# A change to a kernel

A Trainium2 kernel in Tile for eight cores. Each change is traced through the code before it is run; then its result is given, and at the end why.

## The inputs

From the reference program:

~~~python
D_MODEL = 1024
BATCH = 1
SEQ = 1024
DEPTH = 1
CTX_LEN = 256
GRID_W = 64
A_CHUNK = 2 * GRID_W
A_WIDTH = D_MODEL
A_GROUPS = 8
A_GROUP_DIM = A_WIDTH // A_GROUPS
GLA_HEADS = 4
GLA_DK = D_MODEL // 2
GLA_DV = D_MODEL
GLA_HEAD_K = GLA_DK // GLA_HEADS
GLA_HEAD_V = GLA_DV // GLA_HEADS
GLA_GATE_RANK = 16
GLA_TAU = 16.0
GLA_CHUNK = 64
N_EXPERTS = 16
N_EXPERT_GROUPS = 4
EXPERTS_PER_GROUP = N_EXPERTS // N_EXPERT_GROUPS
TOP_K = 2
D_EXPERT = 3 * D_MODEL // 2
MOE_BLOCK = 128
EPS = 1e-6
IN_SIZES = (2 * A_WIDTH, GLA_DK, GLA_DK, GLA_DV, GLA_DV, GLA_GATE_RANK, GLA_GATE_RANK, 2 * D_MODEL)
IN_COLS = sum(IN_SIZES)
kernel_name = "hybrid_gmlp_gla_moe_diffusion_block"
_drawn_inputs = setup_float32
def setup_float32(seed: int = 0) -> dict:
    key = jax.random.key(0)
    ks = iter(jax.random.split(key, 32))
    nrm = lambda shape, std: jax.random.normal(next(ks), shape, jnp.float32) * std
    L = DEPTH
    return {
        "x": nrm((BATCH, SEQ, D_MODEL), 1.0),
        "c": nrm((BATCH, D_MODEL), 1.0),
        "ctx": nrm((BATCH, CTX_LEN, D_MODEL), 1.0),
        "c_ctx": nrm((D_MODEL,), 1.0),
        "w_mod": nrm((L, D_MODEL, 6 * D_MODEL), 0.5 * D_MODEL ** -0.5),
        "b_mod": nrm((L, 6 * D_MODEL), 0.01),
        "g_norm1": 1.0 + nrm((L, D_MODEL), 0.01),
        "g_norm2": 1.0 + nrm((L, D_MODEL), 0.01),
        "w_in": nrm((L, D_MODEL, IN_COLS), D_MODEL ** -0.5),
        "w_gate2": nrm((L, 2, GLA_GATE_RANK, GLA_DK), GLA_GATE_RANK ** -0.5),
        "b_gate2": nrm((L, 2, GLA_DK), 0.1),
        "gla_norm_g": 1.0 + nrm((L, GLA_DV), 0.01),
        "sgu_ln_g": 1.0 + nrm((L, A_WIDTH), 0.01),
        "sgu_ln_b": nrm((L, A_WIDTH), 0.01),
        "sgu_w": nrm((L, A_GROUPS, A_CHUNK, A_CHUNK), A_CHUNK ** -0.5),
        "sgu_b": 1.0 + nrm((L, A_GROUPS, A_CHUNK), 0.01),
        "w_branch_a": nrm((L, A_WIDTH, D_MODEL), A_WIDTH ** -0.5),
        "w_branch_b": nrm((L, GLA_DV, D_MODEL), GLA_DV ** -0.5),
        "b_branch": nrm((L, 2 * D_MODEL), 0.01),
        "w_out": nrm((L, D_MODEL, D_MODEL), D_MODEL ** -0.5),
        "w_router": nrm((D_MODEL, N_EXPERTS), D_MODEL ** -0.5),
        "b_router": nrm((N_EXPERTS,), 0.01),
        "w_exp_gate": nrm((L, N_EXPERTS, D_MODEL, D_EXPERT), D_MODEL ** -0.5),
        "w_exp_up": nrm((L, N_EXPERTS, D_MODEL, D_EXPERT), D_MODEL ** -0.5),
        "w_exp_down": nrm((L, N_EXPERTS, D_EXPERT, D_MODEL), D_EXPERT ** -0.5),
        "g_final": 1.0 + nrm((D_MODEL,), 0.01),
    }
def setup_float32(seed=0):
    import zlib
    import numpy as np
    out = dict(_drawn_inputs(seed))
    spreads = {}
    factors = {'ctx': 3.81,
     'c_ctx': 5.384,
     'g_norm1': 5.775,
     'g_norm2': 18.203,
     'b_gate2': 4.632,
     'gla_norm_g': 99.708,
     'sgu_ln_g': 94.17,
     'sgu_ln_b': 92.332,
     'sgu_b': 64.0,
     'b_branch': 28.855,
     'b_router': 33.769,
     'g_final': 168.021}
    for name, (base, spread) in spreads.items():
        noise = np.random.default_rng([zlib.crc32(name.encode()), seed]).standard_normal(out[name].shape)
        drawn = base * np.exp(spread * noise) if base else spread * noise
        out[name] = __import__('jax').numpy.asarray(drawn.astype(out[name].dtype))
    for name, factor in factors.items():
        out[name] = (out[name] * factor).astype(out[name].dtype)
    return out
def setup_inputs():
    return {k: jnp.asarray(v).astype(jnp.bfloat16) for k, v in setup_float32(0).items()}
~~~

## The kernel

This version passes the check below. Parts that the changes do not touch are left out, as marked.

~~~python
import math
from concourse import mybir
import concourse.bass as bass
from concourse.kernels.custom_comms.mesh import (
    tile_mesh_allgather_device,
    tile_mesh_alltoall_device,
)
BF = mybir.dt.bfloat16
F32 = mybir.dt.float32
I32 = mybir.dt.int32
U32 = mybir.dt.uint32
ALU = mybir.AluOpType
ACTF = mybir.ActivationFunctionType
AXL = mybir.AxisListType
AX = ("core_a", "core_b", "hbm")
RG = [list(range(8))]
EPS = 1e-6
CAP = 192
OV = 64
K = 1024
def input_shard_spec():
    return {
        "x": (None, AX, None),
        "ctx": (None, AX, None),
        "gla_norm_g": (None, AX),
        "w_exp_gate": (None, AX, None, None),
        "w_exp_up": (None, AX, None, None),
        "w_exp_down": (None, AX, None, None),
    }
def kernel(tc, ins, outs):
    nc = tc.nc
    V, S, G, T, SY = nc.vector, nc.scalar, nc.gpsimd, nc.tensor, nc.sync
# ... lines 33 to 35 left out
    dp = tc.tile_pool(name="dram", bufs=1, space=bass.MemoryType.DRAM)
    with sp as sp, bp as bp, pp as pp, dp as dp:
        cnt = [0]
        def small(shape, dt=F32, name=None):
            cnt[0] += 1
            return sp.tile(shape, dt, name=name or f"sm{cnt[0]}")
        def big(shape, dt, off, name):
            return bp.tile(shape, dt, offset=int(off * K), name=name)
        def ps(shape, dt=F32):
            cnt[0] += 1
            return pp.tile(shape, dt, name=f"ps{cnt[0]}", tag="ps")
        def rsqrt(out, src, eps=EPS, steps=3):
            shp = [src.shape[0], src.shape[1]]
            v, t = small(shp), small(shp)
            V.tensor_scalar(v[:], src, eps, None, op0=ALU.add)
            yi = out.bitcast(I32)
            V.tensor_scalar(yi, v[:].bitcast(I32), 1, None, op0=ALU.logical_shift_right)
            V.tensor_scalar(yi, yi, -1.0, float(0x5F3759DF), op0=ALU.mult, op1=ALU.add)
            V.tensor_scalar(v[:], v[:], -0.5, None, op0=ALU.mult)
            for _ in range(steps):
                V.tensor_tensor(t[:], out, out, op=ALU.mult)
                V.tensor_tensor(t[:], t[:], v[:], op=ALU.mult)
                V.scalar_tensor_tensor(out, t[:], 1.5, out, op0=ALU.add, op1=ALU.mult)
        def ag(out, in_, stream=None):
            tile_mesh_allgather_device(tc, out, in_, "R p f -> S p R f", replica_groups=RG, stream=stream)
        def split(hi, lo, src):
            S.copy(hi, src)
            V.tensor_tensor(lo, src, hi, op=ALU.subtract)
        def acc(out, pairs, first=True, last=True):
            n = len(pairs)
            for i, (l, r) in enumerate(pairs):
                T.matmul(out, lhsT=l, rhs=r, start=(first and i == 0), stop=(last and i == n - 1))
# ... lines 68 to 70 left out
        hd = pid // 2
        warm = small([128, 3])
        V.memset(warm[:], 0.0)
        S.activation(warm[:, 2:3], warm[:, 2:3], ACTF.Exp)
        cvec = small([128, 2, 8], BF)
        SY.dma_start(out=cvec[:, 0], in_=ins["c"][0].rearrange("(p k) -> p k", k=8))
# ... lines 77 to 79 left out
        S.dma_start(out=rows[0:8], in_=ins["g_norm1"][0].rearrange("(r p) -> r p", p=128))
# ... lines 81 to 86 left out
        S.dma_start(out=xt[:], in_=ins["x"][0])
        S.dma_start(out=ct[:], in_=ins["ctx"][0])
        S.dma_start(out=rows[8:16], in_=ins["g_norm2"][0].rearrange("(r p) -> r p", p=128))
        S.dma_start(out=rows[16:24], in_=ins["g_final"].rearrange("(r p) -> r p", p=128))
        S.dma_start(out=rows[32:33], in_=ins["gla_norm_g"][0].rearrange("(r p) -> r p", p=128))
# ... lines 92 to 102 left out
        def wcols(dst, c0):
            SY.dma_start(out=dst, in_=wi[:, :, bass.ds(c0, 128)])
        wcols(winK[:], hd * 128 + 2560)
        wcols(winVV[:, 0], pid * 128 + 3072)
        def load_mod2():
            for m in range(2, 6):
                SY.dma_start(out=wmod[:, m], in_=wm[:, :, bass.ds(pid * 128 + 1024 * m, 128)])
# ... lines 110 to 117 left out
        G.affine_select(out=ident[:], in_=ones[:], pattern=[[1, 128]], compare_op=ALU.is_equal, fill=0.0, base=0, channel_multiplier=-1)
# ... lines 119 to 123 left out
        G.affine_select(out=mask[:, 0], in_=ones[:], pattern=[[1, 128]], compare_op=ALU.is_ge, fill=0.0, base=0, channel_multiplier=-1)
        G.memset(mask[0:64, 0, 64:128], 0.0)
        G.affine_select(out=mask[:, 1], in_=ones[:], pattern=[[-1, 128]], compare_op=ALU.is_ge, fill=0.0, base=0, channel_multiplier=1)
        G.memset(mask[64:128, 1, 0:64], 0.0)
        tri = small([128, 128], BF, "tri")
        G.affine_select(out=tri[:], in_=ones[:], pattern=[[1, 128]], compare_op=ALU.is_ge, fill=0.0, base=-1, channel_multiplier=-1)
# ... lines 130 to 156 left out
        th = small([128, 2, 8])
        S.activation(th[:], cvec[:], ACTF.Exp, scale=-1.0)
        V.tensor_scalar(th[:], th[:], 1.0, None, op0=ALU.add)
        V.reciprocal(th[:], th[:])
# ... lines 161 to 169 left out
        def modpart(m0, m1):
            n = m1 - m0
            pm = ps([128, n, 4])
            for m in range(m0, m1):
                for k in range(8):
                    T.matmul(pm[:, m - m0], lhsT=wmod[:, m, k], rhs=sc[:, k], start=(k == 0), stop=(k == 7))
            mine = small([128, n, 2], F32)
            V.tensor_tensor(mine[:], pm[:, :, 0:2], vec[:, 24 + m0 : 24 + m1].unsqueeze(2).broadcast_to([128, n, 2]), op=ALU.add)
            V.tensor_tensor(mine[:], mine[:], pm[:, :, 2:4], op=ALU.add)
            mv_ = small([128, 8, n, 2], F32)
            ag(mv_[:].rearrange("p r a b -> p r (a b)"), mine[:].rearrange("p a b -> p (a b)"))
            return mv_
# ... lines 182 to 187 left out
        for (src, n, col) in own:
            S.activation(junk[:n], src[:], ACTF.Square, accum_out=ss[:n, col : col + 1])
        V.tensor_scalar(ss[:], ss[:], 1.0 / 1024, None, op0=ALU.mult)
        rr = small([128, 2])
# ... lines 192 to 206 left out
        A = small([128, 8, 2])
# ... lines 208 to 223 left out
        for k in range(8):
            S.activation(hsx[:, 0, k], xr[0][:, k], ACTF.Identity, scale=A[:, k, 0:1], bias=mod1[:, k, 0, 0:1])
        ag(hx_hi[:].rearrange("p r k t -> p r (k t)"), hsx[:, 0].rearrange("p k t -> p (k t)"), stream="b")
        for k in range(8):
            V.tensor_scalar(h32[:, k], xr[0][:, k], A[:, k, 0:1], mod1[:, k, 0, 0:1], op0=ALU.mult, op1=ALU.add)
        V.tensor_tensor(hsx[:, 1], h32[:], hsx[:, 0], op=ALU.subtract)
        KA = [(k, a) for k in range(8) for a in range(2)]
        plr = ps([32, 160])
        acc(plr[:, 0:128], [(wlr[:, k], hsx[:, a, k]) for k, a in KA])
        acc(plr[:, 128:160], [(wlr[:, k], hsc[:, k, a]) for k, a in KA])
        lro = small([64, 160], BF, "lro")
        V.tensor_copy(lro[0:32], plr[:])
# ... lines 236 to 239 left out
        C_U, C_R, C_GB, C_GA = winU, winB2[:, 0], winB2[:, 1], winB2[:, 2]
# ... lines 241 to 246 left out
        def wload(nm, off):
            w = big([128, 8, 1024], BF, off, nm)
            for j in range(4):
                SY.dma_start(
                    out=w[:, 2 * j : 2 * j + 2],
                    in_=ins[nm][0].rearrange("(k p) f -> p k f", p=128)[:, 2 * j : 2 * j + 2],
                )
            return w
        def eload(nm_, e, off):
            n = 12 if nm_ == "w_exp_down" else 8
            w = big([128, n, 12288 // n], BF, off, f"{nm_}{e}")
            src = ins[nm_][0, e].rearrange("(k p) f -> p k f", p=128)
            for j in range(0, n, 2):
                SY.dma_start(out=w[:, j : j + 2], in_=src[:, j : j + 2])
            return w
# ... lines 262 to 274 left out
        gate0 = eload("w_exp_gate", 0, 118)
        dn = {}
        def load_dn(e, i, off, n=4):
            w = big([128, n, 1024], BF, off, f"down{e}{i}")
            src = ins["w_exp_down"][0, e].rearrange("(k p) f -> p k f", p=128)
            for j in range(0, n, 2):
                SY.dma_start(out=w[:, j : j + 2], in_=src[:, 4 * i + j : 4 * i + j + 2])
            for j in range(n):
                dn[e, 4 * i + j] = w[:, j]
        qT = big([128, 1024], F32, 60, "qT")
        kT = big([128, 1280], F32, 64, "kT")
# ... lines 286 to 289 left out
        def half(a, h, k):
            return hT[a][:, 4 * h : 4 * h + 4, k]
        for a2 in range(2):
            V.tensor_copy(hTc[:, :, a2].rearrange("p k r t -> p r k t"), hcx[:, :, :, a2])
        pkc = ps([128, 256])
        acc(pkc[:], [(winK[:, k], hTc[:, k, a2].rearrange("p r t -> p (r t)")) for k, a2 in KA])
        S.copy(kT[:, 0:256], pkc[:])
        for j in range(2):
            p = ps([128, 128])
            acc(p[:], [(hTc[:, k, a, 4 * j : 4 * j + 4].rearrange("p r t -> p (r t)"), winVV[:, 0, k]) for k, a in KA])
            S.copy(v[:, j], p[:])
        pkq = [ps([128, 512]) for _ in range(4)]
        for a in range(2):
            for i, p in enumerate(pkq):
                pass
                acc(p[:], [((winK, winQ)[i // 2][:, k], half(a, i % 2, k)) for k in range(8)], first=(a == 0), last=(a == 1))
        for i, p in enumerate(pkq):
            if i < 2:
# ... lines 308 to 314 left out
        for d in range(2):
            bg = vec[:, 33 + d : 34 + d]
            for j, (t0, n) in enumerate(((0, 256), (256, 512), (768, 512))):
                p = ps([128, 512])
                rhs = lrA[:, :, 128:160] if j == 0 else lrA[:, 4 * j - 4 : 4 * j, 0:128]
                T.matmul(p[:, :n], lhsT=wg2[:, d], rhs=rhs, start=True, stop=True)
                S.activation(a0[:, d, t0 : t0 + n], p[:, :n], ACTF.Abs, bias=bg)
                V.tensor_scalar(zm[:, d, t0 : t0 + n], p[:, :n], bg, 0.0, op0=ALU.add, op1=ALU.min)
        S.activation(a0[:], a0[:], ACTF.Exp, scale=-1.0)
        for d in range(2):
            S.activation(a0[:, d], a0[:, d], ACTF.Ln, bias=1.0)
        b = big([128, 2, 1280], F32, 74, "b")
        for d in range(2):
# ... lines 328 to 336 left out
        for d in range(2):
            last = 63 if d == 0 else 0
            S.activation(dl[:, d], b[:, d].rearrange("p (n c) -> p n c", c=64)[:, :, last], ACTF.Exp, scale=1.0 / 16)
            S.activation(ki[:, d], b[:, d], ACTF.Exp, scale=-1.0 / 16)
            S.activation(qi[:, d], b[:, d, 256:], ACTF.Exp, scale=1.0 / 16, bias=qb[:])
            V.tensor_tensor(ki[:, d], kT[:], ki[:, d], op=ALU.mult)
            V.tensor_tensor(qi[:, d], qT[:], qi[:, d], op=ALU.mult)
# ... lines 344 to 349 left out
        for r in range(8):
            p = ps([128, 256])
            acc(p[:], [(hT[a][:, r, k], winVV[:, :, k]) for k, a in KA])
            S.copy(v[:, 2 + r], p[:, 0:128])
            S.copy(sndA[:, r, 0:128], p[:, 128:256])
        S.activation(sndA[:, :, 0:128], sndA[:, :, 0:128], ACTF.Gelu_apprx_tanh)
        def cproj(c0, h):
            p = ps([128, 512])
            acc(p[:], [(c0[:, k], half(a, h, k)) for k, a in KA])
            return p
        hb = small([128, 3], F32, "hb")
        V.tensor_scalar(hb[:], vec[:, 30:33], 0.5, None, op0=ALU.mult)
        def gate(gi, c0, h):
            p = cproj(c0, h)
            S.activation(
                sndB[:, 4 * h : 4 * h + 4, 128 * gi : 128 + 128 * gi],
                p[:].rearrange("p (r t) -> p r t", t=128),
                ACTF.Tanh,
                scale=0.5,
                bias=hb[:, gi : gi + 1],
            )
        def rproj(h):
            p = cproj(C_R, h)
            tr = big([128, 512], F32, 32 + 2 * h, f"tr{h}")
            S.activation(tr[:], p[:], ACTF.Tanh, scale=0.5)
            V.scalar_tensor_tensor(tr[:], tr[:], 1.0, p[:], op0=ALU.add, op1=ALU.mult)
            V.tensor_scalar(
                sndB[:, 4 * h : 4 * h + 4, 256:384], tr[:].rearrange("p (r t) -> p r t", t=128), hb[:, 2:3], None, op0=ALU.mult
            )
        mod2 = modpart(2, 6)
        def md(seg, k):
            return mod2[:, k, seg - 2, 0:1]
        for h in range(2):
            p = cproj(C_U, h)
            S.activation(sndA[:, 4 * h : 4 * h + 4, 128:256], p[:].rearrange("p (r t) -> p r t", t=128), ACTF.Gelu_apprx_tanh)
        rcvA = big([128, 8, 256], F32, 158, "rcvA")
        tile_mesh_alltoall_device(tc, rcvA[:], sndA[:], replica_groups=RG, stream="b")
# ... lines 387 to 411 left out
        def state(d, i):
            return st[d][:, i - 1] if i < 4 else Sb[d][:, order[d][i] - 4]
        def steps(g):
            for d in range(2):
                kvp = [ps([128, 2, 128]) for _ in range(2)]
                todo = range(4 * g, min(4 * g + 4, 19))
                for i in todo:
                    c = order[d][i]
                    pr = slice(64 * (c % 2), 64 * (c % 2) + 64)
                    T.matmul(kvp[c % 2][:, i % 4 // 2], lhsT=ksT[pr, d, c // 2], rhs=v[pr, c // 2], start=True, stop=True)
                for i in todo:
# ... lines 423 to 437 left out
        gate(0, C_GA, 0)
        vgt = rcvA[:, :, 0:128]
        bst = small([128, 2, 6])
        mv = small([128, 2])
        for i in range(2):
            V.bn_stats(bst[:, i], vgt[:, 4 * i : 4 * i + 4])
        V.bn_aggr(mv[:], bst[:].rearrange("p a b -> p (a b)"))
        rs = small([128, 1])
        rsqrt(rs[:], mv[:, 1:2])
        V.tensor_scalar(vgt, vgt, mv[:, 0:1], rs[:], op0=ALU.subtract, op1=ALU.mult)
        V.tensor_tensor(vgt, vgt, lng[:].rearrange("p (a b) -> p a b", b=128), op=ALU.mult)
        V.tensor_tensor(vgt, vgt, lnb[:].rearrange("p (a b) -> p a b", b=128), op=ALU.add)
        vnh = big([128, 2, 8, 128], BF, 32, "vnh")
        split(vnh[:, 0], vnh[:, 1], vgt)
        wrf = small([128, 8, 16], F32)
        V.tensor_copy(wrf[:], wr[:])
        pcb = ps([1, 16])
        for k in range(8):
            T.matmul(pcb[:], lhsT=md(3, k), rhs=wrf[:, k], start=(k == 0), stop=(k == 7))
        cbr = small([1, 16])
        V.tensor_tensor(cbr[:], pcb[:], br[:], op=ALU.add)
        pcb2 = ps([128, 16])
        T.matmul(pcb2[:], lhsT=ones_f[0:1], rhs=cbr[:], start=True, stop=True)
        cb = small([128, 16])
        V.tensor_copy(cb[:], pcb2[:])
        g1h = small([128, 8])
        V.tensor_scalar(g1h[:], mod2[:, :, 0, 0], 0.5, None, op0=ALU.mult)
        A2 = small([128, 8])
        V.scalar_tensor_tensor(A2[:], mod2[:, :, 2, 0], 1.0, vec[:, 8:16], op0=ALU.add, op1=ALU.mult)
        order_sp.__exit__(None, None, None)
        order_pe = tc.manual_schedule(engines={mybir.EngineType.SP, mybir.EngineType.PE})
        order_pe.__enter__()
        osnd = big([128, 8, 128], F32, 74, "osnd")
        for j in range(2):
            p = ps([128, 4, 128])
            for i in range(4):
                r = 4 * j + i
                T.matmul(p[:, i], lhsT=v[:, 2 + r], rhs=att[:, 0, r], start=True, stop=False)
                for d in range(2):
                    for hh in range(2):
                        c = 2 * r + hh
                        T.matmul(
                            p[:, i, 64 * hh : 64 * hh + 64],
                            lhsT=Sb[d][:, c],
                            rhs=qi[:, d, 64 * c : 64 * c + 64],
                            start=False,
                            stop=False,
                            skip_group_check=True,
                        )
                T.matmul(p[:, i], lhsT=v[:, 2 + r], rhs=att[:, 1, r], start=False, stop=True)
            S.copy(osnd[:, 4 * j : 4 * j + 4], p[:])
        orc = big([128, 8, 128], F32, 78, "orc")
        tile_mesh_alltoall_device(tc, orc[:], osnd[:], replica_groups=RG, stream="c")
        gate(0, C_GA, 1)
        rcvB = big([128, 8, 384], F32, 0, "rcvB")
        tile_mesh_alltoall_device(tc, rcvB[:], sndB[:], replica_groups=RG, stream="b")
        GA_, GB_, SR_ = slice(0, 128), slice(128, 256), slice(256, 384)
        wab.append(wload("w_branch_b", 44))
        wab.append(wload("w_out", 20))
        AT = big([128, 2, 8, 128], BF, 36, "AT")
        for j in range(2):
            jj = slice(4 * j, 4 * j + 4)
            p = ps([128, 4, 128])
            for i in range(4):
                g = 4 * j + i
                acc(p[:, i], [(vnh[:, 0, g], sgT[:, g]), (vnh[:, 1, g], sgT[:, g]), (ones[0:1, :], sgb[:, g])])
            u = rcvA[:, jj, 128:256]
            V.tensor_tensor(u, p[:], u, op=ALU.mult)
            split(AT[:, 0, jj], AT[:, 1, jj], u)
        osq = big([128, 8, 128], F32, 64, "osq")
        V.tensor_tensor(osq[:], orc[:], orc[:], op=ALU.mult)
        po = ps([128, 4])
        for h in range(4):
            acc(po[:, h : h + 1], [(osq[:, 2 * h + j], o256[:]) for j in range(2)])
        ro = small([128, 4])
        rsqrt(ro[:], po[:])
        dgo = big([128, 4, 128], F32, 72, "dgo")
        for h in range(4):
            V.tensor_scalar(dgo[:, h], ident_f[:], ro[:, h : h + 1], None, op0=ALU.mult)
        def lin(w, src, j):
            p = ps([128, 4, 128])
            for i in range(4):
                d = 4 * j + i
                acc(p[:, i], [(w[:, k, 128 * d : 128 * d + 128], src[:, a, k]) for k, a in KA])
            return p
        gat = big([128, 8, 128], F32, 60, "gat")
        ya = [lin(wab[0], AT, 0)]
        prb = ps([128, 4, 128])
        T.matmul(prb[:], lhsT=ones_f[:], rhs=dgo[:], start=True, stop=True)
        ya.append(lin(wab[0], AT, 1))
        BT32 = big([128, 8, 128], F32, 68, "BT32")
        V.tensor_tensor(BT32[:], orc[:], rcvB[:, :, SR_], op=ALU.mult)
        for j in range(2):
            V.tensor_tensor(BT32[:, j::2], BT32[:, j::2], prb[:], op=ALU.mult)
        BT = big([128, 2, 8, 128], BF, 82, "BT")
        split(BT[:, 0], BT[:, 1], BT32[:])
        for j in range(2):
            jj = slice(4 * j, 4 * j + 4)
            V.scalar_tensor_tensor(gat[:, jj], rcvB[:, jj, GA_], 1.0, ya[j][:], op0=ALU.add, op1=ALU.mult)
        S.activation(warm[:, 0:1], gat[:, 7, 0:1], ACTF.Exp, scale=0.0)
        yb = [lin(wab[1], BT, j) for j in range(2)]
        up0 = eload("w_exp_up", 0, 142)
        load_dn(0, 1, 174)
        load_dn(1, 0, 48)
        GT32 = big([128, 8, 128], F32, 86, "GT32")
        GT = big([128, 2, 8, 128], BF, 90, "GT")
        for j in range(2):
            jj = slice(4 * j, 4 * j + 4)
            V.scalar_tensor_tensor(GT32[:, jj], rcvB[:, jj, GB_], 1.0, yb[j][:], op0=ALU.add, op1=ALU.mult)
            V.tensor_tensor(GT32[:, jj], gat[:, jj], GT32[:, jj], op=ALU.add)
            split(GT[:, 0, jj], GT[:, 1, jj], GT32[:, jj])
        first = [ps([128, 128]) for _ in range(4)]
        for kh in range(2):
            for d in range(4):
                acc(
                    first[d][:],
                    [(wab[2][:, k, 128 * d : 128 * d + 128], GT[:, a, k]) for a in range(2) for k in range(4 * kh, 4 * kh + 4)],
                    first=(kh == 0),
                    last=(kh == 1),
                )
        second = [ps([128, 128]) for _ in range(4)]
        for d in range(4):
            acc(second[d][:], [(wab[2][:, k, 512 + 128 * d : 640 + 128 * d], GT[:, a, k]) for k, a in KA])
        yo = [p[:] for p in first + second]
        x1 = small([128, 8, 128], F32, "x1")
        sq = big([128, 8, 128], BF, 102, "sq")
        hA = big([128, 8, 128], F32, 94, "hA")
        hi = big([128, 8, 128], BF, 98, "hi")
        lo = big([128, 8, 128], BF, 100, "lo")
        for j in range(2):
            jj = slice(4 * j, 4 * j + 4)
            for k in range(4 * j, 4 * j + 4):
                V.scalar_tensor_tensor(x1[:, k], yo[k], g1h[:, k : k + 1], xT[:, k], op0=ALU.mult, op1=ALU.add)
            for k in range(4 * j, 4 * j + 4, 2):
                S.activation(sq[:, k : k + 2], x1[:, k : k + 2], ACTF.Square)
            for k in range(4 * j, 4 * j + 4):
                V.tensor_scalar(hA[:, k], x1[:, k], A2[:, k : k + 1], None, op0=ALU.mult)
            split(hi[:, jj], lo[:, jj], hA[:, jj])
        pr2, pl, ph = ps([128, 1]), ps([128, 16]), ps([128, 8, 128], BF)
        for j in range(2):
            kk = range(4 * j, 4 * j + 4)
            acc(pr2[:], [(sq[:, k], o1024[:]) for k in kk], first=(j == 0), last=(j == 1))
            acc(pl[:], [((hi, lo)[a][:, k], wr[:, k]) for a in range(2) for k in kk], first=(j == 0), last=(j == 1))
            for k in kk:
                T.transpose(ph[:, k], hi[:, k], ident[:])
        r2 = small([128, 1])
        rsqrt(r2[:], pr2[:], steps=2)
        ag_s = big([128, 1024], BF, 56, "ag_s")
        S.activation(ag_s[:], ph[:].rearrange("p a b -> p (a b)"), ACTF.Copy, scale=r2[:])
        h2d = dp.tile([1024, 1024], BF, name="h2d")
        tile_mesh_allgather_device(tc, h2d[:, 0:512], ag_s[:, 0:512], "R p f -> S (R p) f", replica_groups=RG, stream="b")
        lg = small([128, 16])
        V.scalar_tensor_tensor(lg[:], pl[:], r2[:], cb[:], op0=ALU.mult, op1=ALU.add)
        nm = small([128, 1])
        V.tensor_reduce(nm[:], lg[:], axis=AXL.X, op=ALU.max, negate=True)
        pr_ = small([128, 4, 4])
        S.activation(pr_[:].rearrange("p a b -> p (a b)"), lg[:], ACTF.Exp, bias=nm[:])
        pairs = small([128, 4, 6])
        V.tensor_tensor(pairs[:, :, 0:3], pr_[:, :, 0:3], pr_[:, :, 1:4], op=ALU.add)
        V.tensor_tensor(pairs[:, :, 3:5], pr_[:, :, 0:2], pr_[:, :, 2:4], op=ALU.add)
        V.tensor_tensor(pairs[:, :, 5:6], pr_[:, :, 0:1], pr_[:, :, 3:4], op=ALU.add)
        gs = small([128, 8])
        G.memset(gs[:], -1.0)
        V.tensor_reduce(gs[:, 0:4], pairs[:], axis=AXL.X, op=ALU.max)
        gm, gi_ = small([128, 8]), small([128, 8], U32)
        V.max(gm[:], gs[:])
        V.max_index(gi_[:], gm[:], gs[:])
        gf = small([128, 1])
        V.tensor_copy(gf[:], gi_[:, 0:1])
        gneg = small([128, 4])
        V.tensor_scalar(gneg[:], io16[:, 0:4], gf[:], -3.0, op0=ALU.not_equal, op1=ALU.mult)
        pmk = small([128, 4, 4])
        V.tensor_tensor(pmk[:], pr_[:], gneg[:].unsqueeze(2).broadcast_to([128, 4, 4]), op=ALU.add)
        pf = pmk[:].rearrange("p a b -> p (a b)")
        pay = small([128, 16], U32, "pay")
        V.max(pay[:, 0:8].bitcast(F32), pf)
        V.max_index(pay[:, 8:16], pay[:, 0:8].bitcast(F32), pf)
        pall = small([128, 8, 16], U32, "pall")
        ag(pall[:], pay[:], stream="c")
        tile_mesh_allgather_device(tc, h2d[:, 512:1024], ag_s[:, 512:1024], "R p f -> S (R p) f", replica_groups=RG, stream="b")
        eq = small([128, 2, 8, 2], F32, "eq")
        for i in range(2):
            V.tensor_tensor(
                eq[:, i], pall[:, :, 8 + i : 9 + i].broadcast_to([128, 8, 2]), eid[:].unsqueeze(1).broadcast_to([128, 8, 2]), op=ALU.is_equal
            )
        M = Mp[:, 7:15]
        V.tensor_tensor(M, eq[:, 0], eq[:, 1], op=ALU.add)
        prk = ps([128, 8, 2])
        T.matmul(prk[:], lhsT=tri[:], rhs=M, start=True, stop=False)
        for j in range(1, 8):
            T.matmul(prk[:], lhsT=ones[:], rhs=Mp[:, 7 - j : 15 - j], start=False, stop=(j == 7))
        pc = ps([128, 8, 2])
        T.matmul(pc[:], lhsT=ones[:], rhs=M, start=True, stop=True)
        rk = small([128, 8, 2], F32, "rk")
        V.scalar_tensor_tensor(rk[:], prk[:], 1.0, M, op0=ALU.add, op1=ALU.mult)
        V.tensor_scalar(rk[:], rk[:], -1.0, None, op0=ALU.add)
        P_ = big([128, 8, 2, CAP], BF, 72, "P_")
        PT = big([128, 3, 1024], BF, 80, "PT")
        xs = big([128, 3, 1024], BF, 0, "xs")
        hh = big([128, 2, 12, 256], BF, 86, "hh")
        main = (slice(0, 128), slice(128, 256))
        shared = (slice(128, 256), slice(0, 128))
        G.memset(hh[:, 0, :, 192:256], 0.0)
        G.memset(hh[:, 1, :, 0:64], 0.0)
        pieces = ((0, 4), (4, 2), (6, 2))
        ys = [big([128, 8, n, 128], BF, 98 + 2 * k0, f"ys{k0}") for k0, n in pieces]
        sh2 = mod2[:, :, 1, 0]
        def gather(p, xrow):
            pc_, ix = small([128, 2]), small([128, 1], I32)
            V.tensor_copy(pc_[:], p[:])
            V.scalar_tensor_tensor(ix[:], pc_[:, 1:2], 128.0, pc_[:, 0:1], op0=ALU.mult, op1=ALU.add)
            G.indirect_dma_start(
                out=xrow, out_offset=None, in_=h2d[:, :], in_offset=bass.IndirectOffsetOnAxis(ap=ix[:, 0:1], axis=0)
            )
        def slotsum(parts, rhs):
            p = ps([128, 2])
            for sl, lh, e in parts:
                for r in range(8):
                    T.matmul(p[sl], lhsT=lh(r), rhs=rhs(r, e), start=(r == 0), stop=(r == 7))
            return p
        def tok(r, e):
            return prc[:, r]
        def wt(r, e):
            return whl[:, r, e]
        swt = small([128, 4], F32, "swt")
        blocks = [[(slice(0, 128), lambda r, e=e: P_[:, r, e, 0:128], e)] for e in range(2)]
        blocks.append([(slice(64 * e, 64 * e + 64), lambda r, e=e: P_[:, r, e, 128:192], e) for e in range(2)])
        for r in range(8):
            V.tensor_scalar(P_[:, r, 0], iota[:], rk[:, r, 0:1], None, op0=ALU.is_equal)
        gather(slotsum(blocks[0], tok), xs[:, 0])
        for r in range(8):
            V.tensor_scalar(P_[:, r, 1], iota[:], rk[:, r, 1:2], None, op0=ALU.is_equal)
        gather(slotsum(blocks[2], tok), xs[:, 2])
        gather(slotsum(blocks[1], tok), xs[:, 1])
        whl = small([128, 8, 2, 2], BF, "whl")
        tv = pall[:].bitcast(F32)
        wsum, wn, we = small([128, 8]), small([128, 8, 2]), small([128, 2, 8, 2])
        V.tensor_tensor(wsum[:], tv[:, :, 0], tv[:, :, 1], op=ALU.add)
        V.reciprocal(wsum[:], wsum[:])
        V.tensor_tensor(wn[:], tv[:, :, 0:2], wsum[:].unsqueeze(2).broadcast_to([128, 8, 2]), op=ALU.mult)
        for i in range(2):
            V.tensor_tensor(we[:, i], eq[:, i], wn[:, :, i : i + 1].broadcast_to([128, 8, 2]), op=ALU.mult)
        V.tensor_tensor(we[:, 0], we[:, 0], we[:, 1], op=ALU.add)
        V.tensor_copy(whl[:, :, :, 0], we[:, 0])
        V.tensor_tensor(whl[:, :, :, 1], we[:, 0], whl[:, :, :, 0], op=ALU.subtract)
        for i in range(3):
            V.tensor_reduce(swt[:, i : i + 1], slotsum(blocks[i], wt)[:], axis=AXL.X, op=ALU.add)
        cn, cm = small([128, 2]), small([128, 1])
        V.tensor_reduce(cn[:], pc[:].rearrange("p r e -> p e r"), axis=AXL.X, op=ALU.add)
        V.tensor_tensor(cm[:], cn[:, 0:1], cn[:, 1:2], op=ALU.max)
        nxi = small([128, 2], I32, "nxi")
        V.tensor_scalar(nxi[:, 0:1], cm[:], CAP + 0.5, None, op0=ALU.is_gt)
        for j in range(3):
            G.memset(ys[j][:], 0.0)
        def transposed(dst, p):
            V.tensor_tensor(dst, p, sh2.unsqueeze(2).broadcast_to([128, 8, p.shape[2]]), op=ALU.add)
        def pt_block(dst, get):
            p = ps([128, 8, 128], BF)
            for r in range(8):
                for (sl, src) in get(r):
                    T.transpose(p[sl, r], src, ident[:])
            S.copy(dst, p[:].rearrange("p a b -> p (a b)"))
        for sb in range(2):
            pt_block(PT[:, sb], lambda r: [(slice(0, 128), P_[:, r, sb, 0:128])])
        pt_block(PT[:, 2], lambda r: [(slice(64 * e, 64 * e + 64), P_[:, r, e, 128:192]) for e in range(2)])
        xg = big([128, 8, 2, 256], BF, 72, "xg")
        for sb in (0, 2, 1):
            p = ps([128, 8, 128], BF)
            for d in range(8):
                T.transpose(p[:, d], xs[:, sb, 128 * d : 128 * d + 128], ident[:])
            if sb < 2:
                transposed(xg[:, :, sb, main[sb]], p[:])
            else:
                transposed(xg[:, :, 0, 128:192], p[:, :, 0:64])
                transposed(xg[:, :, 1, 64:128], p[:, :, 64:128])
        gate1 = eload("w_exp_gate", 1, 0)
        up1 = eload("w_exp_up", 1, 24)
        load_dn(1, 1, 56, 8)
        wexp = [(gate0, up0), (gate1, up1)]
        def gate_up(e, src, n, dst):
            for f in range(12):
                p = ps([128, 2, n])
                for i in range(2):
                    w = wexp[e][i]
                    for k in range(8):
                        T.matmul(p[:, i], lhsT=w[:, k, 128 * f : 128 * f + 128], rhs=src(k), start=(k == 0), stop=(k == 7))
                S.activation(dst(f), p[:, 0], ACTF.Silu)
                V.tensor_tensor(dst(f), dst(f), p[:, 1], op=ALU.mult)
        big_cap = nc.values_load(nxi[0:1, 0:1], min_val=0, max_val=1)
        for arm in tc.Switch(big_cap, 2, "cap"):
            if arm == 0:
                gate_up(0, lambda k: xg[:, k, 0, 0:192], CAP, lambda f: hh[:, 0, f, 0:192])
                gate_up(1, lambda k: xg[:, k, 1, 64:256], CAP, lambda f: hh[:, 1, f, 64:256])
                continue
            sp_, cap, colr = small([128, 1]), small([128, 2]), small([128, 8, 2], F32)
            V.tensor_scalar(sp_[:], cn[:, 0:1], -128.0, 0.0, op0=ALU.add, op1=ALU.max)
            V.tensor_scalar(sp_[:], sp_[:], 128.0, None, op0=ALU.min)
            V.tensor_scalar(cap[:, 0:1], sp_[:], 128.0, None, op0=ALU.add)
            V.tensor_scalar(cap[:, 1:2], sp_[:], -1.0, 256.0, op0=ALU.mult, op1=ALU.add)
            V.tensor_scalar(colr[:], rk[:], 127.5, -1024.0, op0=ALU.is_lt, op1=ALU.mult)
            V.scalar_tensor_tensor(colr[:], rk[:], -128.0, colr[:], op0=ALU.add, op1=ALU.add)
            V.tensor_scalar(colr[:, :, 1], colr[:, :, 1], sp_[:], None, op0=ALU.add)
            P2 = big([128, 8, 128], BF, 114, "P2")
            xs2 = big([128, 1024], BF, 116, "xs2")
            for r in range(8):
                V.tensor_scalar(P2[:, r], iota[:, 0:128], colr[:, r, 0:1], None, op0=ALU.is_equal)
                V.scalar_tensor_tensor(P2[:, r], iota[:, 0:128], colr[:, r, 1:2], P2[:, r], op0=ALU.is_equal, op1=ALU.add)
            gather(slotsum([(slice(0, 128), lambda r: P2[:, r], 0)], tok), xs2[:])
            pw4 = ps([128, 2, 2])
            for r in range(8):
                T.matmul(pw4[:], lhsT=P2[:, r], rhs=whl[:, r], start=(r == 0), stop=(r == 7))
            w2, own, mk = small([128, 2]), small([128, 1]), mask
            V.tensor_reduce(w2[:], pw4[:], axis=AXL.X, op=ALU.add)
            V.tensor_tensor(own[:], pcol[:], sp_[:], op=ALU.is_lt)
            V.tensor_tensor(w2[:, 0:1], w2[:, 0:1], w2[:, 1:2], op=ALU.subtract)
            V.scalar_tensor_tensor(swt[:, 2:3], w2[:, 0:1], own[:], w2[:, 1:2], op0=ALU.mult, op1=ALU.add)
            V.tensor_scalar(mk[:, 0], iota[:, 0:128], sp_[:], None, op0=ALU.is_lt)
            V.tensor_scalar(mk[:, 1], iota[:, 0:128], sp_[:], None, op0=ALU.is_ge)
            pt_block(PT[:, 2], lambda r: [(slice(0, 128), P2[:, r])])
            p = ps([128, 8, 128], BF)
            for d in range(8):
                T.transpose(p[:, d], xs2[:, 128 * d : 128 * d + 128], ident[:])
            for e in range(2):
                xsh = xg[:, :, e, shared[e]]
                transposed(xsh, p[:])
                V.tensor_tensor(xsh, xsh, mk[:, e : e + 1].broadcast_to([128, 8, 128]), op=ALU.mult)
            for e in range(2):
                gate_up(e, lambda k: xg[:, k, e], 256, lambda f: hh[:, e, f])
            ex, gt, nxf = small([128, 2]), small([128, 2, 16]), small([128, 2])
            V.tensor_tensor(ex[:], cn[:], cap[:], op=ALU.subtract)
            for e in range(2):
                V.tensor_scalar(gt[:, e], thr[:], ex[:, e : e + 1], None, op0=ALU.is_lt)
            V.tensor_reduce(nxf[:], gt[:], axis=AXL.X, op=ALU.add)
            V.tensor_tensor(nxi[:, 1:2], nxf[:, 0:1], nxf[:, 1:2], op=ALU.max)
            V.tensor_scalar(cap[:], cap[:], -float(OV), None, op0=ALU.add)
            V.tensor_tensor(rk[:], rk[:], cap[:].unsqueeze(1).broadcast_to([128, 8, 2]), op=ALU.subtract)
            nx = nc.values_load(nxi[0:1, 1:2], min_val=0, max_val=14)
            with tc.If(nx > 0):
                with tc.For_i(0, nx, 1):
                    fl = xg[:].rearrange("p a b c -> p (a b c)")
                    Po = fl[:, 0:1024].rearrange("p (r e c) -> p r e c", r=8, e=2)
                    PTo, xso = fl[:, 1024:2048], fl[:, 2048:3072]
                    xgo = fl[:, 3072:4096].rearrange("p (k e c) -> p k e c", k=8, e=2)
                    hho = big([128, 2, 12, OV], BF, 114, "hho")
                    V.tensor_scalar(rk[:], rk[:], -float(OV), None, op0=ALU.add)
                    for r in range(8):
                        for e in range(2):
                            V.tensor_scalar(Po[:, r, e], iota[:, 0:OV], rk[:, r, e : e + 1], None, op0=ALU.is_equal)
                    ob = [(slice(64 * e, 64 * e + 64), lambda r, e=e: Po[:, r, e], e) for e in range(2)]
                    gather(slotsum(ob, tok), xso)
                    V.tensor_reduce(swt[:, 3:4], slotsum(ob, wt)[:], axis=AXL.X, op=ALU.add)
                    pt_block(PTo, lambda r: [(slice(64 * e, 64 * e + 64), Po[:, r, e]) for e in range(2)])
                    p = ps([128, 8, 128], BF)
                    for d in range(8):
                        T.transpose(p[:, d], xso[:, 128 * d : 128 * d + 128], ident[:])
                    for e in range(2):
                        transposed(xgo[:, :, e], p[:, :, 64 * e : 64 * e + 64])
                    for e in range(2):
                        gate_up(e, lambda k: xgo[:, k, e], OV, lambda f: hho[:, e, f])
                    for j, (k0, n) in enumerate(pieces):
                        cs_ = slice(128 * k0, 128 * (k0 + n))
                        p = ps([128, 128 * n])
                        for e in range(2):
                            acc(p[64 * e : 64 * e + 64], [(hho[:, e, f], dn[e, f][:, cs_]) for f in range(12)])
                        V.tensor_scalar(xso[:, cs_], p[:], swt[:, 3:4], None, op0=ALU.mult)
                        for d in range(n):
                            for th_ in range(2):
                                p = ps([128, 512])
                                dd = k0 + d
                                T.matmul(p[:], lhsT=xso[:, 128 * dd : 128 * dd + 128], rhs=PTo[:, 512 * th_ : 512 * th_ + 512], start=True, stop=True)
                                ysl = ys[j][:, 4 * th_ : 4 * th_ + 4, d]
                                V.scalar_tensor_tensor(ysl, p[:].rearrange("p (r t) -> p r t", t=128), md(5, dd), ysl, op0=ALU.mult, op1=ALU.add)
        gfb = big([128, 1024], BF, 142, "gfb")
        SY.dma_start(out=gfb[:], in_=ins["g_final"].rearrange("(a d) -> a d", a=1).broadcast_to([128, 1024]))
        yx = big([128, 3, 1024], BF, 72, "yx")
        yr = [big([128, 8, n, 128], BF, 118 + 2 * k0, f"yr{k0}") for k0, n in pieces]
        def down(j):
            k0, n = pieces[j]
            cs_ = slice(128 * k0, 128 * (k0 + n))
            for e in range(2):
                p = ps([128, 128 * n])
                acc(p[:], [(hh[:, e, f, main[e]], dn[e, f][:, cs_]) for f in range(12)])
                V.tensor_scalar(yx[:, e, cs_], p[:], swt[:, e : e + 1], None, op0=ALU.mult)
            p = ps([128, 128 * n])
            acc(p[:], [(hh[:, e, f, shared[e]], dn[e, f][:, cs_]) for e in range(2) for f in range(12)])
            V.tensor_scalar(yx[:, 2, cs_], p[:], swt[:, 2:3], None, op0=ALU.mult)
        def combine(j):
            k0, n = pieces[j]
            for d in range(n):
                for th_ in range(2):
                    p = ps([128, 512])
                    dd = k0 + d
                    acc(p[:], [(yx[:, sb, 128 * dd : 128 * dd + 128], PT[:, sb, 512 * th_ : 512 * th_ + 512]) for sb in range(3)])
                    ysl = ys[j][:, 4 * th_ : 4 * th_ + 4, d]
                    V.scalar_tensor_tensor(ysl, p[:].rearrange("p (r t) -> p r t", t=128), md(5, dd), ysl, op0=ALU.mult, op1=ALU.add)
            tile_mesh_alltoall_device(
                tc, yr[j][:].rearrange("p r k t -> p r (k t)"), ys[j][:].rearrange("p r k t -> p r (k t)"), replica_groups=RG, stream="bcd"[j]
            )
        def gather_x1(j):
            k0, n = pieces[j]
            p = ps([128, 128 * n])
            for i in range(n):
                T.matmul(p[:, 128 * i : 128 * i + 128], lhsT=x1[:, k0 + i], rhs=ident_f[:], start=(i == 0), stop=False, skip_group_check=True)
            return p
        def gather_sum(j, p):
            k0, n = pieces[j]
            for i in range(n):
                for r in range(8):
                    T.matmul(p[:, 128 * i : 128 * i + 128], lhsT=yr[j][:, r, i], rhs=ident[:], start=False, stop=False, skip_group_check=True)
            T.matmul(p[:], lhsT=ones[0:1, :], rhs=zrow[:, 0 : 128 * n], start=False, stop=True, skip_group_check=True)
            S.activation(junk2[:, 0 : 128 * n], p[:], ACTF.Square, accum_out=ssf[:, j : j + 1])
        zrow = big([1, 512], BF, 138, "zrow")
        G.memset(zrow[:], 0.0)
        junk2 = big([128, 512], F32, 134, "junk2")
        ssf = small([128, 3])
        down(0)
        combine(0)
        down(1)
        combine(1)
        down(2)
        x2 = [gather_x1(j) for j in range(3)]
        combine(2)
        S.activation(warm[:, 1:2], hh[:, 1, 11, 0:1], ACTF.Sqrt, scale=0.0, bias=1.0)
        for j in range(3):
            gather_sum(j, x2[j])
        r3 = small([128, 1])
        V.tensor_reduce(r3[:], ssf[:], axis=AXL.X, op=ALU.add)
        S.activation(r3[:], r3[:], ACTF.Sqrt, scale=1.0 / 1024, bias=epsb[:])
        V.reciprocal(r3[:], r3[:])
        ov = outs[0][0].rearrange("(r p) d -> p r d", p=128)
        for j in range(2):
            oo = big([128, 512], BF, 136 + j, f"oo{j}")
            for (k0, n), p in zip(pieces, x2):
                if k0 // 4 == j:
                    c = 128 * k0
                    V.scalar_tensor_tensor(
                        oo[:, c - 512 * j : c - 512 * j + 128 * n], p[:], r3[:], gfb[:, c : c + 128 * n], op0=ALU.mult, op1=ALU.mult
                    )
            oall = big([128, 8, 512], BF, 144 + 8 * j, f"oall{j}")
            ag(oall[:], oo[:], stream="bc"[j])
            SY.dma_start(out=ov[:, :, 512 * j : 512 * j + 512], in_=oall[:])
        order_pe.__exit__(None, None, None)
~~~

## The check

Each version is built for the chip and then run in the instruction-level simulator with its race detector on. The run must end, and the outputs must be finite and agree with the reference within bounds. A version can fail by a data race, a semaphore race, a deadlock, NaN or inf, wrong values, a read of memory that it has not written, or a refusal by the build. The simulator fills memory that was never written with NaN and refuses most reads of bytes that still belong to an earlier tile. Tile gives a tile its slot at its first write; tiles of one tag take their slots in the order in which the code first writes them, while other ready work may be reordered; a deadlock over slots is found when the kernel is built. The race detector takes semaphore waits and drains, with what follows from them, as order. Queue order serves between TensorE's matmuls and transposes, except in the row-tile case below; on another engine it does not order a compute instruction's write after an earlier compute instruction's read, whatever the distance. It also counts as data races, when nothing orders them, two engines on one PSUM bank and 32-partition quadrant, reads included; two matmuls from different row tiles of one tiling mode into one bank and quadrant; and two Pool instructions in which different Q7 cores both read or both write the same 16 partitions, the cores being counted from each operand's start partition. A wait on an engine's compute instruction covers its earlier compute instructions. Most reads of SBUF or PSUM bytes last written under another tensor's name are refused, padding included.

## Change 1, to the kernel above

~~~diff
--- before.py
+++ after.py
@@ -637,8 +637,6 @@
         hh = big([128, 2, 12, 256], BF, 86, "hh")
         main = (slice(0, 128), slice(128, 256))
         shared = (slice(128, 256), slice(0, 128))
-        G.memset(hh[:, 0, :, 192:256], 0.0)
-        G.memset(hh[:, 1, :, 0:64], 0.0)
         pieces = ((0, 4), (4, 2), (6, 2))
         ys = [big([128, 8, n, 128], BF, 98 + 2 * k0, f"ys{k0}") for k0, n in pieces]
         sh2 = mod2[:, :, 1, 0]
@@ -723,11 +721,19 @@
                         T.matmul(p[:, i], lhsT=w[:, k, 128 * f : 128 * f + 128], rhs=src(k), start=(k == 0), stop=(k == 7))
                 S.activation(dst(f), p[:, 0], ACTF.Silu)
                 V.tensor_tensor(dst(f), dst(f), p[:, 1], op=ALU.mult)
+        yx = xg[:].rearrange("p a b c -> p (a b c)")[:, 0:3072].rearrange("p (b d) -> p b d", b=3)
         big_cap = nc.values_load(nxi[0:1, 0:1], min_val=0, max_val=1)
         for arm in tc.Switch(big_cap, 2, "cap"):
             if arm == 0:
                 gate_up(0, lambda k: xg[:, k, 0, 0:192], CAP, lambda f: hh[:, 0, f, 0:192])
                 gate_up(1, lambda k: xg[:, k, 1, 64:256], CAP, lambda f: hh[:, 1, f, 64:256])
+                for j in range(2):
+                    p = ps([128, 512])
+                    cs_ = slice(512 * j, 512 * j + 512)
+                    for f in range(12):
+                        T.matmul(p[0:64], lhsT=hh[:, 0, f, 128:192], rhs=dn[0, f][:, cs_], start=(f == 0), stop=(f == 11))
+                        T.matmul(p[64:128], lhsT=hh[:, 1, f, 64:128], rhs=dn[1, f][:, cs_], start=(f == 0), stop=(f == 11))
+                    V.tensor_scalar(yx[:, 2, cs_], p[:], swt[:, 2:3], None, op0=ALU.mult)
                 continue
             sp_, cap, colr = small([128, 1]), small([128, 2]), small([128, 8, 2], F32)
             V.tensor_scalar(sp_[:], cn[:, 0:1], -128.0, 0.0, op0=ALU.add, op1=ALU.max)
@@ -807,9 +813,13 @@
                                 T.matmul(p[:], lhsT=xso[:, 128 * dd : 128 * dd + 128], rhs=PTo[:, 512 * th_ : 512 * th_ + 512], start=True, stop=True)
                                 ysl = ys[j][:, 4 * th_ : 4 * th_ + 4, d]
                                 V.scalar_tensor_tensor(ysl, p[:].rearrange("p (r t) -> p r t", t=128), md(5, dd), ysl, op0=ALU.mult, op1=ALU.add)
+            for j in range(2):
+                p = ps([128, 512])
+                cs_ = slice(512 * j, 512 * j + 512)
+                acc(p[:], [(hh[:, e, f, shared[e]], dn[e, f][:, cs_]) for e in range(2) for f in range(12)])
+                V.tensor_scalar(yx[:, 2, cs_], p[:], swt[:, 2:3], None, op0=ALU.mult)
         gfb = big([128, 1024], BF, 142, "gfb")
         SY.dma_start(out=gfb[:], in_=ins["g_final"].rearrange("(a d) -> a d", a=1).broadcast_to([128, 1024]))
-        yx = big([128, 3, 1024], BF, 72, "yx")
         yr = [big([128, 8, n, 128], BF, 118 + 2 * k0, f"yr{k0}") for k0, n in pieces]
         def down(j):
             k0, n = pieces[j]
@@ -818,9 +828,6 @@
                 p = ps([128, 128 * n])
                 acc(p[:], [(hh[:, e, f, main[e]], dn[e, f][:, cs_]) for f in range(12)])
                 V.tensor_scalar(yx[:, e, cs_], p[:], swt[:, e : e + 1], None, op0=ALU.mult)
-            p = ps([128, 128 * n])
-            acc(p[:], [(hh[:, e, f, shared[e]], dn[e, f][:, cs_]) for e in range(2) for f in range(12)])
-            V.tensor_scalar(yx[:, 2, cs_], p[:], swt[:, 2:3], None, op0=ALU.mult)
         def combine(j):
             k0, n = pieces[j]
             for d in range(n):
@@ -857,7 +864,7 @@
         down(2)
         x2 = [gather_x1(j) for j in range(3)]
         combine(2)
-        S.activation(warm[:, 1:2], hh[:, 1, 11, 0:1], ACTF.Sqrt, scale=0.0, bias=1.0)
+        S.activation(warm[:, 1:2], hh[:, 1, 11, 128:129], ACTF.Sqrt, scale=0.0, bias=1.0)
         for j in range(3):
             gather_sum(j, x2[j])
         r3 = small([128, 1])
~~~

### Trace

1. The diff, hunk by hunk.
 - Hunk 1 removes two Pool memsets of `hh`: columns 192:256 of expert 0 and 0:64 of expert 1.
 - Hunk 2a makes `yx` a view of `xg`: elements 0:3072 of 4096, shaped [128, 3, 1024].
 - Hunk 2b adds to arm 0 a shared-block down projection: two `ps` tiles of [128, 512], matmuls into `p[0:64]` and `p[64:128]`, and a Vector write of `yx[:, 2]`.
 - Hunk 3 adds the shared projection to the end of arm 1 and removes the separate `yx` tile at offset 72.
 - Hunk 4 removes the shared part of `down(j)`.
 - Hunk 5 moves the warm-up read to `hh[:, 1, 11, 128:129]`.

2. Does anything still read the columns that the memsets covered? Arm 0 writes `hh[:, 0, f, 0:192]` and `hh[:, 1, f, 64:256]` for f = 0 to 11. Its readers after `gate_up` are now `hh[:, 0, f, 128:192]`, `hh[:, 1, f, 64:128]`, `main[0]` = 0:128, `main[1]` = 128:256 and column 128 of expert 1. All five lie inside the written ranges. Arm 1 writes `hh[:, e, f]` over all 256 columns and then reads `shared[0]` = 128:256 and `shared[1]` = 0:128, so it is covered too. The old warm read at column 0 would have been unwritten in arm 0; the diff moves it.

3. Is the arm 0 arithmetic the same? Before, output row s summed `hh[:, 0, f, 128 + s]` and `hh[:, 1, f, s]`. For s = 0 to 63 the expert 1 term was zero, and for s = 64 to 127 the expert 0 term was column 192 and above, also zero. Now rows 0:64 take expert 0 columns 128:192 and rows 64:128 take expert 1 columns 64:128. Row 0 is expert 0 slot 128, row 63 is slot 191, row 64 is expert 1 column 64 and row 127 is column 127. This agrees with `PT[:, 2]`, which puts expert e's slots 128:192 at rows 64e. The scale `swt[:, 2:3]` is ready from the `slotsum(blocks[2], wt)` reduction before the switch.

4. Legality and flags of the interleaved groups. At f = 0 both matmuls have start; `p[0:64]` touches quadrants 0 and 1, and `p[64:128]` touches quadrants 2 and 3. The question is whether the second start wipes the first group's partial sum. The Trainium skill's PSUM page gives the zero region as the bank times the quadrants written, and says that groups in different quadrants of one bank are independent. M = 64 fills whole quadrants, so no bits spill over. At f = 5 both add; at f = 11 both stop. Output is 512 fp32 = 2048 bytes, exactly one bank.

5. Do these two matmuls collide as row tiles? Both lhsT operands span all 128 partitions, so both use the same rows of the array and differ only in column tile. Start partitions 0 and 64 are legal column positions, and the existing `p[64 * e : 64 * e + 64]` in the overflow loop uses them. Interleaving open groups in one bank, without `skip_group_check`, is new in the printed code; a checker keyed on bank alone could object, but the hardware rule in step 4 gives no conflict. Vector reads all of `p` after both groups end, as a tracked dependency.

6. `yx` as a view of `xg`. `xg` is [128, 8, 2, 256] in bf16, 8192 bytes at 72 to 80 KiB. `yx[:, 2]` is elements 2048:3072, which is `xg[:, 4:6]`. Who still reads those bytes? In arm 0, `gate_up(1, ...)` reads every `xg[:, k, 1, 64:256]` up to f = 11. The shared matmuls need `hh[:, 1, 11]`, made from that last product, so the Vector write into `yx[:, 2]` waits on matmuls that come later on TensorE. That wait covers the `xg` reads, and the accesses are under one tile, so they are tracked as well. For j = 1 the write is elements 2560:3072, again after those reads.

7. Arm 1 and the overflow loop. The loop reuses `fl` of the same `xg`: `Po` 0:1024, `PTo` 1024:2048, `xso` 2048:3072, `xgo` 3072:4096. The new block stands at the arm's indentation, after `with tc.If(nx > 0)`, so `yx[:, 2]` is written only once the loop has finished using `xso`. Inside the loop `hho` is used, not `hh`, so `hh` still holds the main result. `swt[:, 2:3]` has been rewritten from `w2` earlier in the arm. The product is the old one, with 512-wide column cuts in place of 512, 256 and 256.

8. Reads of `yx` afterwards. `down(j)` writes `yx[:, 0]` and `yx[:, 1]`, elements 0:2048, and `combine(j)` reads all three blocks. Every byte was written under the name `xg`, so no foreign-name read arises. `yx[:, 2]` is complete for all 1024 columns before `combine(0)`, in either arm. `PT` begins at 80 KiB, `hh` at 86 and the last `load_dn` tile ends at 56 + 16 = 72, so nothing overlaps. No later printed tile takes 72 to 80 while `yx` lives.

9. Weights: arm 0 now needs `dn[e, f]` for all 24 keys before the switch ends. `load_dn(0, 1, 174)`, `load_dn(1, 0, 48)` and `load_dn(1, 1, 56, 8)` are issued before; the other expert 0 loads stand partly in left-out lines, but arm 1's overflow loop already uses all keys.

10. The slot of `hh`. With the memsets gone, its first write is the Silu in arm 0, inside the switch, though it is read after it. The old owners at 86 to 98 KiB are `GT32`, `GT` and `hA`. Their readers finish before `hi`, the collectives and the gathers that feed `xg`, so the Silu's wait on a TensorE product follows them by dataflow in either arm. The Trainium skill does not say how Tile books a tile first written inside an arm. The Pool queue loses only the memsets' own waits; the `ys` memsets target other bytes and have their own dependencies.

11. Slots of tag `ps`: each added tile is released after one Vector read, in program order on TensorE, and no new tile is held across another need. That leaves no cycle.

12. Weighing: values, coverage and order all close. The riskiest new access is the Vector write of `yx[:, 2]` over `xg`, closed by its dependence on `hh[:, 1, 11]` through the shared matmuls. What remains is the handling of interleaved groups and of `hh` first written in an arm. The forecast is that the version passes.

Verdict before the run: it passes the check (chance of passing: 79 in 100).

### Result

The version passed the check.

## Why change 1 passed

A near version read memory that it had not written, or went out of bounds:

~~~text
concourse.bass_interp.WorkerFailure: Worker process crashed during simulation: 1 (exit code 1), 2 (exit code 1), 3 (exit code 1), 4 (exit code 1), 5 (exit code 1), 6 (exit code 1), 7 (exit code 1), 8 (exit code 1)
Worker 1 raised RuntimeError: Attempt to read data for sbuf tensor hh_1898 (id: 157) accessed memory that's potentially conflicting with
- hA_1754 (line 43, id: 133)
(The other workers' errors are in this exception's `raised`, and on stderr.)
~~~

From that version to this one:

~~~diff
--- before.py
+++ after.py
@@ -865,5 +865,5 @@
         x2 = [gather_x1(j) for j in range(3)]
         combine(2)
-        S.activation(warm[:, 1:2], hh[:, 1, 11, 0:1], ACTF.Sqrt, scale=0.0, bias=1.0)
+        S.activation(warm[:, 1:2], hh[:, 1, 11, 128:129], ACTF.Sqrt, scale=0.0, bias=1.0)
         for j in range(3):
             gather_sum(j, x2[j])
~~~

Removing the two `G.memset` lines leaves `hh[:, 0, :, 192:256]` and `hh[:, 1, :, 0:64]` without a writer when arm 0 runs, since its `gate_up` calls write only `0:192` of expert 0 and `64:256` of expert 1. The version holds only if no read reaches those columns on that arm.

The down reads were cut to fit: `hh[:, 0, f, 128:192]` and `hh[:, 1, f, 64:128]` inside arm 0, with the full-width `shared[e]` product moved into arm 1, which writes all 256 columns.

The easiest read to miss is the table warm-up `S.activation(warm[:, 1:2], hh[:, 1, 11, 0:1], ACTF.Sqrt, scale=0.0, bias=1.0)`. Its value is irrelevant, but it is still a read, and column 0 lies in the part once zeroed. The near version differs only there. Its message, a read of `hh` in conflict with `hA`, fits: `hA` is 4 KiB at 94, inside `hh` at 86 to 98, and expert 1's f = 11 row begins 23 * 512 = 11776 bytes into `hh`, at 97.5 KiB, within `hA`. Column 128 is written by both arms.

The deciding rule, that most reads of bytes still belonging to an earlier tile are refused, comes from the stated check, and the message shows it applied to `hh`. In the kernel before the change the memset protected the column.

On a chip. No chip run of this version is shown, and a pass in the simulator leaves that open.

The trace in hindsight. The forecast was right. Step 2 decided it: it listed arm 0's written ranges against every reader after `gate_up` and named the moved warm read, which is exactly what the near version lacked. One clause of step 10 is false: the readers of `hA` do not finish before `hi`, since `split` makes `hi` by reading `hA` and its subtract then reads both `hA` and `hi` to make `lo`. Its conclusion stands, because `lo` feeds `pl`, the routing and the gathers that fill `xg`. The run settles the doubts left in steps 4, 5 and 10: the check accepted the two interleaved groups in one bank, no PSUM race was reported, and `hh` first written inside an arm was accepted. Whether both arms executed is not shown. Step 12 named the `yx[:, 2]` write as riskiest, while the near version's fault lay at the warm read that step 2 had closed. Step 9 rested partly on left-out lines for expert 0's remaining `load_dn` calls.

To carry over. When a change removes a memset that padded part of a tile, list every later read of that tile on each arm against the ranges still written, including reads whose value is multiplied by zero, such as an activation-table warm-up.
